# Keys reordered to token rows by VectorE block transposes and a DRAM round trip, replacing the TensorE transposes in the chunk loop

A Trainium2 kernel in raw Bass, reviewed for correctness before it was run.

## The reference

~~~python
import jax, jax.numpy as jnp
from jax import lax
import numpy as np
D_MODEL = 1024
BATCH = 1
SEQ = 4096
DEPTH = 1
D_MIX = D_MODEL
D_POOL = D_MIX // 2
D_MLSTM = D_MIX - D_POOL
POOL_WINDOWS = (2, 4, 8, 16)
N_POOL_GROUPS = len(POOL_WINDOWS)
POOL_GROUP_DIM = D_POOL // N_POOL_GROUPS
N_HEADS = 4
HEAD_DIM = D_MLSTM // N_HEADS
CONV_WIDTH = 4
CHUNK = 128
EPS = 1e-6
OFF_U = 0
OFF_ZP = OFF_U + D_POOL
OFF_Q = OFF_ZP + D_POOL
OFF_K = OFF_Q + D_MLSTM
OFF_V = OFF_K + D_MLSTM
OFF_O = OFF_V + D_MLSTM
OFF_ZM = OFF_O + D_MLSTM
OFF_G = OFF_ZM + D_MLSTM
D_IN_PROJ = OFF_G + 2 * N_HEADS
kernel_name = "hymba_pool_mlstm_adaln_block"
def rms_norm(x, g):
    xf = x.astype(jnp.float32)
    y = xf * lax.rsqrt(jnp.mean(xf * xf, axis=-1, keepdims=True) + EPS)
    return (y * g.astype(jnp.float32)).astype(x.dtype)
def causal_pool_mixer(u, w_pool, ls_pool):
    B, S, _ = u.shape
    ug = u.astype(jnp.float32).reshape(B, S, N_POOL_GROUPS, POOL_GROUP_DIM)
    cs = jnp.cumsum(ug, axis=1)
    pos = jnp.arange(1, S + 1, dtype=jnp.float32)
    outs = []
    for g, w in enumerate(POOL_WINDOWS):
        c_g = cs[:, :, g]
        lag = jnp.pad(c_g[:, :S - w], ((0, 0), (w, 0), (0, 0)))
        mean = (c_g - lag) / jnp.minimum(pos, float(w))[None, :, None]
        outs.append(mean - ug[:, :, g])
    pooled = jnp.stack(outs, axis=2)
    y = jnp.einsum('bsgc,gcd->bsgd', pooled, w_pool.astype(jnp.float32))
    y = y.reshape(B, S, D_POOL) * ls_pool.astype(jnp.float32)
    return y.astype(u.dtype)
def causal_depthwise_conv(x, w, b):
    S = x.shape[1]
    xp = jnp.pad(x, ((0, 0), (CONV_WIDTH - 1, 0), (0, 0)))
    y = b
    for j in range(CONV_WIDTH):
        y = y + w[j] * xp[:, j:j + S]
    return y
def _mlstm_chunk_step(carry, inp):
    C, n, m = carry
    q, k, v, ig, lf = inp
    L = q.shape[2]
    b = jnp.cumsum(lf, axis=-1)
    causal = jnp.tril(jnp.ones((L, L), dtype=bool))
    d_log = jnp.where(causal, b[..., :, None] - b[..., None, :] + ig[..., None, :], -jnp.inf)
    inter_log = b + m[..., None]
    m_t = jnp.maximum(inter_log, jnp.max(d_log, axis=-1))
    dmat = jnp.exp(d_log - m_t[..., None])
    inter = jnp.exp(inter_log - m_t)
    s = jnp.einsum('bhtd,bhsd->bhts', q, k) * dmat
    num = jnp.einsum('bhts,bhsd->bhtd', s, v) + inter[..., None] * jnp.einsum('bhvd,bhtd->bhtv', C, q)
    den = jnp.sum(s, axis=-1) + inter * jnp.einsum('bhd,bhtd->bht', n, q)
    h = num / jnp.maximum(jnp.abs(den), jnp.exp(-m_t))[..., None]
    b_last = b[..., -1]
    w_log = b_last[..., None] - b + ig
    m_new = jnp.maximum(b_last + m, jnp.max(w_log, axis=-1))
    w = jnp.exp(w_log - m_new[..., None])
    decay = jnp.exp(b_last + m - m_new)
    C_new = decay[..., None, None] * C + jnp.einsum('bhs,bhsv,bhsd->bhvd', w, v, k)
    n_new = decay[..., None] * n + jnp.einsum('bhs,bhsd->bhd', w, k)
    return (C_new, n_new, m_new), h
def _to_chunks(a):
    B, S = a.shape[:2]
    a = a.reshape((B, S // CHUNK, CHUNK) + a.shape[2:])
    return jnp.swapaxes(jnp.moveaxis(a, 1, 0), 2, 3)
def mlstm_chunkwise(q, k, v, ig, lf):
    B, S, H, dh = q.shape
    f32 = jnp.float32
    k = k / jnp.sqrt(jnp.asarray(dh, f32)).astype(k.dtype)
    xs = tuple(_to_chunks(a.astype(f32)) for a in (q, k, v, ig, lf))
    carry0 = (jnp.zeros((B, H, dh, dh), f32), jnp.zeros((B, H, dh), f32), jnp.zeros((B, H), f32))
    _, hs = lax.scan(_mlstm_chunk_step, carry0, xs)
    hs = jnp.moveaxis(jnp.swapaxes(hs, 2, 3), 0, 1)
    return hs.reshape(B, S, H, dh)
def setup_inputs(seed: int = 0) -> dict:
    key = jax.random.key(seed)
    ks = jax.random.split(key, 16)
    nrm = jax.random.normal
    f32 = jnp.float32
    x = nrm(ks[0], (BATCH, SEQ, D_MODEL), f32)
    c = nrm(ks[1], (BATCH, D_MODEL), f32)
    norm_g = 1.0 + 0.02 * nrm(ks[2], (DEPTH, D_MODEL), f32)
    w_ada = 0.5 * D_MODEL ** -0.5 * nrm(ks[3], (DEPTH, D_MODEL, 3 * D_MODEL), f32)
    b_ada = 0.01 * nrm(ks[4], (DEPTH, 3 * D_MODEL), f32)
    w_in = D_MODEL ** -0.5 * nrm(ks[5], (DEPTH, D_MODEL, D_IN_PROJ), f32)
    b_igate = 0.1 * nrm(ks[6], (DEPTH, N_HEADS), f32)
    b_fgate = jnp.linspace(3.0, 6.0, N_HEADS, dtype=f32)[None, :] + 0.1 * nrm(ks[7], (DEPTH, N_HEADS), f32)
    b_gates = jnp.concatenate([b_igate, b_fgate], axis=-1)
    conv_w = 0.5 * nrm(ks[8], (DEPTH, CONV_WIDTH, 2 * D_MLSTM), f32)
    conv_b = 0.02 * nrm(ks[9], (DEPTH, 2 * D_MLSTM), f32)
    w_pool = POOL_GROUP_DIM ** -0.5 * nrm(ks[10], (DEPTH, N_POOL_GROUPS, POOL_GROUP_DIM, POOL_GROUP_DIM), f32)
    ls_pool = 1.0 + 0.1 * nrm(ks[11], (DEPTH, D_POOL), f32)
    mh_norm_g = 1.0 + 0.02 * nrm(ks[12], (DEPTH, D_MLSTM), f32)
    w_out = D_MIX ** -0.5 * nrm(ks[13], (DEPTH, D_MIX, D_MODEL), f32)
    final_g = 1.0 + 0.02 * nrm(ks[14], (D_MODEL,), f32)
    return {"x": x, "c": c, "norm_g": norm_g, "w_ada": w_ada, "b_ada": b_ada,
            "w_in": w_in, "b_gates": b_gates, "conv_w": conv_w, "conv_b": conv_b,
            "w_pool": w_pool, "ls_pool": ls_pool, "mh_norm_g": mh_norm_g,
            "w_out": w_out, "final_g": final_g}
def reference(x, c, norm_g, w_ada, b_ada, w_in, b_gates, conv_w, conv_b,
              w_pool, ls_pool, mh_norm_g, w_out, final_g):
    B, S, _ = x.shape
    for l in range(DEPTH):
        mod = jax.nn.silu(c) @ w_ada[l] + b_ada[l]
        shift, scale, gate = jnp.split(mod, 3, axis=-1)
        h = rms_norm(x, norm_g[l]) * (1.0 + scale[:, None, :]) + shift[:, None, :]
        proj = h @ w_in[l]
        u = proj[..., OFF_U:OFF_ZP]
        z_pool = proj[..., OFF_ZP:OFF_Q]
        pool_out = causal_pool_mixer(u, w_pool[l], ls_pool[l]) * jax.nn.silu(z_pool)
        qk = jax.nn.silu(causal_depthwise_conv(proj[..., OFF_Q:OFF_V], conv_w[l], conv_b[l]))
        q = qk[..., :D_MLSTM].reshape(B, S, N_HEADS, HEAD_DIM)
        k = qk[..., D_MLSTM:].reshape(B, S, N_HEADS, HEAD_DIM)
        v = proj[..., OFF_V:OFF_O].reshape(B, S, N_HEADS, HEAD_DIM)
        o_gate = jax.nn.sigmoid(proj[..., OFF_O:OFF_ZM])
        z_mlstm = proj[..., OFF_ZM:OFF_G]
        gates = (proj[..., OFF_G:] + b_gates[l]).astype(jnp.float32)
        ig = gates[..., :N_HEADS]
        lf = jax.nn.log_sigmoid(gates[..., N_HEADS:])
        hm = mlstm_chunkwise(q, k, v, ig, lf)
        hm = hm * lax.rsqrt(jnp.mean(hm * hm, axis=-1, keepdims=True) + EPS)
        hm = hm.reshape(B, S, D_MLSTM) * mh_norm_g[l].astype(jnp.float32)
        mlstm_out = hm.astype(x.dtype) * o_gate * jax.nn.silu(z_mlstm)
        mix = jnp.concatenate([pool_out, mlstm_out], axis=-1)
        x = x + gate[:, None, :] * (mix @ w_out[l])
    return rms_norm(x, final_g)
_drawn_inputs = setup_inputs
def setup_inputs(seed=0):
    import zlib
    import numpy as np
    out = dict(_drawn_inputs(seed))
    spreads = {}
    factors = {'norm_g': 8.0,
     'b_ada': 8.0,
     'conv_b': 64.0,
     'ls_pool': 3.945,
     'mh_norm_g': 64.0,
     'final_g': 8.827,
     'conv_w': 3.968}
    for name, (base, spread) in spreads.items():
        noise = np.random.default_rng([zlib.crc32(name.encode()), seed]).standard_normal(out[name].shape)
        drawn = base * np.exp(spread * noise) if base else spread * noise
        out[name] = __import__('jax').numpy.asarray(drawn.astype(out[name].dtype))
    for name, factor in factors.items():
        out[name] = (out[name] * factor).astype(out[name].dtype)
    return out
~~~

## The kernel before

This version passed the check below.

Parts that the change does not touch are left out, as marked.

~~~python
from contextlib import ExitStack
import numpy as np
import concourse.bass as bass
from concourse import mybir
F32 = mybir.dt.float32
F32R = mybir.dt.float32r
BF16 = mybir.dt.bfloat16
ALU = mybir.AluOpType
ACT = mybir.ActivationFunctionType
AX = mybir.AxisListType
P = 128
D = 1024
KT = D // P
SEQ = 4096
BLK = 512
NB = SEQ // BLK
NC = BLK // P
NH = 4
CW = 4
WINDOWS = (2, 4, 8, 16)
EPS = 1e-6
OFF_U, OFF_ZP, OFF_Q, OFF_K, OFF_V, OFF_O, OFF_ZM, OFF_G = (512 * i for i in range(8))
QK_SCALE = 1.0 / (4.0 * float(np.sqrt(float(P))))
BIG = 1e38
HALO = 16
RING = 8
LOW = 5
V_UNITS = KT
V_HELD = 4
UNITS = V_UNITS + 2 * 24
TILE_UNITS = V_UNITS + 32
ADA_SUMMED = 5
TASKS = 32
TANHS = 20
SCO_FULLS = 4
S_USES = 1 + SCO_FULLS
B_USES = 5
SLOT = 1152
WV = 512 + 8
V_LO = SLOT // 2
PREPS = 8
WOUT_TILE = 7
DVE_STEPS = 78
C_NG, C_C, C_BA, C_CW, C_CB, C_LS, C_MG, C_END = 0, 8, 16, 40, 72, 80, 84, 88
K_ID, K_TRI, K_BIG, K_END = 0, 128, 256, 384
K_COR = 15 * NH
TASK = {}
# ... lines 48 to 53 left out
SCO = {("qk", j): j + 1 for j in range(NC)}
TILES = [(n, i) for n in ("q", "k", "z", "o") for i in range(4)] + [(n, i) for i in range(4) for n in ("u", "zp")]
TANH_TILES = TILES[:16] + [("zp", i) for i in range(4)]
OFFSET = {"q": OFF_Q, "k": OFF_K, "z": OFF_ZM, "o": OFF_O, "u": OFF_U, "zp": OFF_ZP}
# ... lines 58 to 62 left out
SLOT_UNITS = [[m for m in range(UNITS) if slot(m) == s] for s in range(RING)]
SLOT_LOADS = [len(u) for u in SLOT_UNITS]
RANK = {m: n for u in SLOT_UNITS for n, m in enumerate(u)}
# ... lines 66 to 70 left out
U_UNITS = [unit0("u", g) + half for g in range(4) for half in range(2)]
RAW_UNITS = [m for m in range(UNITS) if m not in U_UNITS]
RAW_NO = {m: n for n, m in enumerate(RAW_UNITS)}
KEEP_FIRST = [m for m in RAW_UNITS if m not in range(V_UNITS + 16, V_UNITS + 32)]
KEEP_SECOND = list(range(V_UNITS + 16, V_UNITS + 32))
KEEP_ORDER = KEEP_FIRST + KEEP_SECOND
FOLD_TILE = 7
def build(nc, x, c, norm_g, w_ada, b_ada, w_in, b_gates, conv_w, conv_b, w_pool, ls_pool, mh_norm_g,
# ... lines 79 to 82 left out
    with ExitStack() as ctx:
        def sb(name, shape, dt=F32):
            return ctx.enter_context(nc.sbuf_tensor("sb_" + name, shape, dt))
        def bank(name):
            return ctx.enter_context(nc.psum_tensor("ps_" + name, [P, 512], F32))
        def sem(name):
            return ctx.enter_context(nc.semaphore(name))
# ... lines 90 to 99 left out
        w_kept = nc.dram_tensor("w_kept", [UNITS, P, SLOT], F32, kind="Internal").ap()
# ... lines 101 to 107 left out
        tanh = sb("tanh", [P, BLK])
        halo_qk, halo_u = sb("halo_qk", [P, 8, CW - 1]), sb("halo_u", [P, NH, HALO])
        silu_zp = sb("silu_zp", [P, BLK])
        dmat_q_in = sb("dmat_q_in", [P, 2, NH, P])
        dmat, q_in = dmat_q_in[:, 0, :, :], dmat_q_in[:, 1, :, :]
        k_w = sb("k_w", [P, NH, P])
        hm = sb("hm", [P, NH, P])
        cmem = sb("cmem", [P, NH, P + 1])
        x_in = sb("x_in", [P, 2, D])
        x_res = sb("x_res", [P, 2, D])
        full = [dmat, k_w]
        normed = qT[:, :, :].rearrange("p (a h) n -> p a (h n)", a=2)
        junk = tanh[:, :].bitcast(BF16)
# ... lines 121 to 130 left out
        ones = sb("ones", [P, 1])
        g_pre = sb("g_pre", [P, NC, 8])
        g_abs, g_e, lf = sb("g_abs", [P, 16]), sb("g_e", [P, 16]), sb("lf", [P, 16])
        b_cum = sb("b_cum", [P, 32])
        a_pad, same_row = sb("a_pad", [P, 32]), sb("same_row", [P, P])
        inter_row = silu_zp[0:16, 0:P]
        aT, cmax, mp_diag = silu_zp[0:16, 0:P], silu_zp[0:16, P:2 * P], silu_zp[0:16, 2 * P:2 * P + 16]
        diag = sb("diag", [P, 16])
        m_prev, m_last = sb("m_prev", [P, 20]), sb("m_last", [P, 16])
        mp_col = sb("mp_col", [16, 1])
        m_row = sb("m_row", [P, P])
        m_row_all, inter_row_all = sb("m_row_all", [P, BLK]), sb("inter_row_all", [P, BLK])
        hm_kept = nc.dram_tensor("hm_kept", [2, P, BLK], F32, kind="Internal").ap()
        rows_kept = nc.dram_tensor("rows_kept", [2, 16, P], F32, kind="Internal").ap()
        expo = sb("expo", [P, 3, 16])
        den_rden = sb("den_rden", [P, 2, NH])
        den, rden = den_rden[:, 0, :], den_rden[:, 1, :]
        h_sq, h_var, h_rs = sb("h_sq", [P, NH]), sb("h_var", [P, NH]), sb("h_rs", [P, NH])
        x_sq, x_var, x_rs = sb("x_sq", [P, 8]), sb("x_var", [P, 8]), sb("x_rs", [P, 8])
        o_sq, o_var, o_rs = sb("o_sq", [P, 2]), sb("o_var", [P, 2]), sb("o_rs", [P, 2])
        mhalf = sb("mhalf", [P, NH])
        acc = [bank("acc0"), bank("acc1")]
        sco = bank("sco")
        bro = bank("bro")
        num = [bank("num0"), bank("num1")]
        kv = [bank("kv0"), bank("kv1")]
        turned = [num[0], num[1], num[0], num[1], acc[0], acc[1], acc[0], acc[1]]
        v_left = [kv[j // 2][:, 256 * (j % 2):256 * (j % 2) + 256] for j in range(NC)]
        v_right = [sco, bro, num[0], num[1]]
        x_turned_to = [kT[:, 0:2, :, :].rearrange("p c (h b) t -> p (c h) b t", b=2),
                       dmat_q_in[:, :, :, :].rearrange("p a (h b) t -> p (a h) b t", b=2)]
        x_sums_at = [bro[:, 0:NC]] * 3 + [kv[1][:, 384:384 + NC]]
        conv = [acc_cv[:, HALO:], hm[:, :, :].rearrange("p h t -> p (h t)")]
        fold_raw = [dmat[:, :, :].rearrange("p h t -> p (h t)"), x_in[:, 0, 0:512]]
        fold_turned = k_w
        ident, tri, bigm = cst[:, K_ID:K_ID + P], cst[:, K_TRI:K_TRI + P], cst[:, K_BIG:K_BIG + P]
        cst_loaded, par_loaded, misc_loaded = sem("cst_loaded"), sem("par_loaded"), sem("misc_loaded")
        rows_zeroed, mhalf_ready = sem("rows_zeroed"), sem("mhalf_ready")
        fg_loaded = sem("fg_loaded")
        ada_loaded, gate_loaded = [sem(f"ada_loaded{g}") for g in range(8)], [sem(f"gate_loaded{k}") for k in range(KT)]
        modulated = sem("modulated")
        ada_summed, ada_used = sem("ada_summed"), sem("ada_used")
        gate_step, gate_summed = sem("gate_step"), sem("gate_summed")
        wout_loaded = [sem(f"wout_loaded{k}") for k in range(KT)]
        wout_scaled, wout_hi_done, wout_lo_done = sem("wout_scaled"), sem("wout_hi_done"), sem("wout_lo_done")
        w_loaded = [sem(f"w_loaded{i}") for i in range(RING)]
        w_hi_done, w_lo_done, w_used = sem("w_hi_done"), sem("w_lo_done"), sem("w_used")
# ... lines 178 to 185 left out
        g_pre_ready, g_abs_done, g_ln_done, lf_ready = sem("g_pre_ready"), sem("g_abs_done"), sem("g_ln_done"), sem("lf_ready")
        g_exp_done = sem("g_exp_done")
        a_ready, diag_ready, m_ready = sem("a_ready"), sem("diag_ready"), sem("m_ready")
        inter_row_ready, expo_ready, expo_done = sem("inter_row_ready"), sem("expo_ready"), sem("expo_done")
        rows_kept_done = sem("rows_kept_done")
        m_row_loaded, inter_row_loaded = sem("m_row_loaded"), sem("inter_row_loaded")
        m_row_read, q_in_ready = sem("m_row_read"), sem("q_in_ready")
        fold_loaded = [sem("fold_loaded0"), sem("fold_loaded1")]
        fold_T, fold_T_copied, fold_mm = sem("fold_T"), sem("fold_T_copied"), sem("fold_mm")
        fold_hi, fold_lo = sem("fold_hi"), sem("fold_lo")
        fold_kept = [sem("fold_kept0"), sem("fold_kept1")]
        y_ready = sem("y_ready")
        hm_turned, hm_kept_done, hm_loaded, hm_mixed = (
            sem("hm_turned"), sem("hm_kept_done"), sem("hm_loaded"), sem("hm_mixed"))
        bro_full, bro_free = sem("bro_full"), sem("bro_free")
        sco_full, sco_free = sem("sco_full"), sem("sco_free")
        acc_full = sem("acc_full")
        acc_free = [sem("acc_free0"), sem("acc_free1")]
        v_done, v_copied_act, v_copied_dve = sem("v_done"), sem("v_copied_act"), sem("v_copied_dve")
        shifted_free, conv_done = sem("shifted_free"), sem("conv_done")
        tanh_ready, qk_ready, o_tanh = sem("tanh_ready"), sem("qk_ready"), sem("o_tanh")
        pooled_ready, k_T, d_exp, k_w_ready = sem("pooled_ready"), sem("k_T"), sem("d_exp"), sem("k_w_ready")
        num_done, kv_done, h_ready, c_done = sem("num_done"), sem("kv_done"), sem("h_ready"), sem("c_done")
        h_sq_done, h_var_done, h_rs_done, hm_ready = sem("h_sq_done"), sem("h_var_done"), sem("h_rs_done"), sem("hm_ready")
        y_hi, y_lo, m_hi, m_lo = sem("y_hi"), sem("y_lo"), sem("m_hi"), sem("m_lo")
        res_loaded = [sem("res_loaded0"), sem("res_loaded1")]
        stored = [sem("stored0"), sem("stored1")]
        o_sq_done, o_var_done, o_rs_done, o_ready = (
            sem("o_sq_done"), sem("o_var_done"), sem("o_rs_done"), sem("o_ready"))
        dve_step = sem("dve_step")
        block = ctx.enter_context(nc.Block())
        gate_sum = x_in[:, 1, :]
        w_in_v = w_in[0].rearrange("(k p) n -> p k n", p=P)
        w_ada_v = w_ada[0].rearrange("(k p) n -> p k n", p=P)
        def reach(eng, sem, value):
            if not (isinstance(value, int) and value <= 0):
                eng.wait_ge(sem, value)
# ... lines 223 to 241 left out
        def both(t, m):
            n, width = (V_LO, WV) if m % UNITS < V_UNITS else (512, 512)
            return t[:, 0:2 * n].rearrange("p (h n) -> p h n", n=n)[:, :, 0:width]
        def chunk(j):
            return slice(P * j, P * j + P)
        def x_count(nb, c):
# ... lines 248 to 257 left out
        def _(sp):
# ... lines 259 to 295 left out
            def load_x(nb, c):
                if c >= 2 or nb > 1:
                    sp.wait_ge(x_turned, (nb - 1) * NC + c - 1)
                else:
                    sp.wait_ge(x_T, PREPS)
                tokens = x[0, bass.ds(nb * BLK + c * P, P), :].rearrange("(j r) (k q n) -> r k j q n", r=32, q=4, n=32)
                for q in range(4):
                    dst = x_in[32 * q:32 * q + 32, c % 2, :].rearrange("r (k j n) -> r k j n", k=KT, j=NC)
                    sp.dma_start(dst, tokens[:, :, :, q, :]).then_inc(x_loaded[c % 2], 16)
            def load_res(b, j):
                reach(sp, o_ready, b * NC + (j - 1))
                sp.dma_start(x_res[:, j % 2, :], x[0, bass.ds(b * BLK + j * P, P), :]).then_inc(res_loaded[j % 2], 16)
            def keep_hm(b, j):
                sp.wait_ge(hm_turned, b * NC + (j + 1))
                sp.dma_start(hm_kept[j % 2].rearrange("p (h n) -> p h n", h=NH), kT[:, j, :, :]).then_inc(hm_kept_done, 16)
            def load_hm(b, j):
                sp.wait_ge(hm_kept_done, 16 * (b * NC + (j + 1)))
                squares = hm_kept[j % 2].rearrange("(t c) (h d r) -> c h t d r", c=32, h=NH, r=32)
                for d in range(4):
                    dst = kT[32 * d:32 * d + 32, j, :, :].rearrange("c h (t r) -> c h t r", r=32)
                    sp.dma_start(dst, squares[:, :, :, d, :]).then_inc(hm_loaded, 16)
            def store(b, j):
                sp.wait_ge(o_ready, b * NC + (j + 1))
                sp.dma_start(out[0, bass.ds(b * BLK + j * P, P), :], normed[:, j % 2, :]).then_inc(stored[j % 2], 16)
            sp.dma_start(cst[:, :], consts[:, 0:K_END]).then_inc(cst_loaded, 16)
            rows = hm[:, 0, :]
            sp.wait_ge(rows_zeroed, 1)
            for at, src in ((C_NG, norm_g[0].rearrange("(t p) -> t p", p=P)), (C_C, c[0].rearrange("(t p) -> t p", p=P)),
# ... lines 324 to 327 left out
                            (C_MG, mh_norm_g[0].rearrange("(t p) -> t p", p=P))):
                sp.dma_start(rows[at:at + src.shape[0], :], src).then_inc(par_loaded, 16)
            def load_ada(g):
                half, pair = g % 2, g // 2
# ... lines 332 to 365 left out
            def one_block(b, last, first=False, second=False):
# ... lines 367 to 370 left out
                for m in range(V_UNITS if first else LOW, UNITS):
# ... lines 372 to 395 left out
                                kept_wait(before(m))
                            load_w(b, m)
                    else:
                        load_w(b, m)
                    if m in wout_units:
                        load_wout(wout_units[m])
                    if m == 46 and first:
                        sp.wait_ge(gate_bc, 1)
                        sp.wait_ge(fold_T, 2 * NH)
                    if m == (46 if first else 42) and not last:
                        load_x(b + 1, 0)
                        load_x(b + 1, 1)
                    if m in (50, 54):
                        keep_hm(b, (m - 50) // 4)
                    if m in (51, 55):
                        load_hm(b, (m - 51) // 4)
                    if m == 50:
                        load_res(b, 0)
                        load_res(b, 1)
                if first:
                    for m in range(UNITS - 4, UNITS):
                        if m in RAW_NO:
                            keep_w(m)
                    for m in range(UNITS - LOW, UNITS):
                        if m in RAW_NO:
# ... lines 421 to 449 left out
        def _(pe):
# ... lines 451 to 461 left out
            pe.wait_ge(par_loaded, 16 * 7)
            pe.transpose(acc[0][:, 0:P], hm[:, 0, :], ident).then_inc(par_T, 1)
            def ada(s):
                for g in (2 * s, 2 * s + 1):
# ... lines 466 to 496 left out
            def one_block(b, last_block, first=False, second=False):
# ... lines 498 to 578 left out
                def fold_product(f):
# ... lines 580 to 582 left out
                    for i in range(4):
                        last = pe.matmul(num[1][:, chunk(i)], fold_turned[:, i, :], wpool[:, f // 2, :], start=True, stop=True)
                    last.then_inc(fold_mm, 1)
                for t, (name, i) in enumerate(TILES[:16]):
                    tile(name, i)
# ... lines 588 to 594 left out
                    if t == 2:
                        bro_wait(2)
                        pe.wait_ge(a_ready, b + 1)
                        pe.transpose(bro[0:32, chunk(0)], a_pad[:, :], ident).then_inc(bro_full, 1)
                    if t == 4:
                        bro_wait(3)
                        pe.wait_ge(diag_ready, b + 1)
                        pe.matmul(bro[:, 0:16], col(ones, 0), diag[:, :], start=True, stop=True).then_inc(bro_full, 1)
                    if t == 6:
                        bro_wait(4)
                        pe.wait_ge(m_ready, b + 1)
                        pe.transpose(bro[:, chunk(0)], m_row[:, :], ident).then_inc(bro_full, 1)
                    if first and 0 <= t - FOLD_TILE - 1 < 2 * NH:
                        fold_product(t - FOLD_TILE - 1)
                    if first and 0 <= t - FOLD_TILE < 2 * NH:
                        fold_transposed(t - FOLD_TILE)
                def heads_to_scores(j):
                    if j == 0:
                        pe.wait_ge(qk_ready, b * 8 + 8)
                        pe.wait_ge(v_copied_act, b + 1)
                        pe.wait_ge(v_copied_dve, b + 1)
                    reach(pe, sco_free, b * S_USES + SCO["qk", j])
                    for h in range(NH):
                        last = pe.matmul(sco[:, chunk(h)], kT[:, j, h, :], qT[:, h, chunk(j)], start=True, stop=True)
                    last.then_inc(sco_full, 1)
                def keys_transposed(j):
                    if first and j == 0:
                        pe.wait_ge(wout_scaled, KT)
                    reach(pe, c_done, b * NC + j)
                    for h in range(NH):
                        last = pe.transpose(kv[1][:, chunk(h)], kT[:, j, h, :], ident)
                    last.then_inc(k_T, 1)
                def numerator_and_update(j):
                    if first and j == 0:
                        pe.wait_ge(fold_lo, 2 * NH)
                    pe.wait_ge(sco_free, b * S_USES + (SCO["qk", j] + 1))
                    pe.wait_ge(q_in_ready, b * NC + (j + 1))
                    reach(pe, h_ready, b * NC + j)
                    for h in range(NH):
                        dst = num[h // 2][:, 129 * (h % 2):129 * (h % 2) + 129]
                        pe.matmul(dst, dmat[:, h, :], v[:, j, h, :], start=True, stop=False)
                        last = pe.matmul(dst, q_in[:, h, :], cmem[:, h, :], start=False, stop=True)
                    last.then_inc(num_done, 1)
                    pe.wait_ge(k_w_ready, b * NC + (j + 1))
                    for h in range(NH):
                        last = pe.matmul(kv[h // 2][:, 129 * (h % 2):129 * (h % 2) + 129], k_w[:, h, :], v[:, j, h, :],
                                         start=True, stop=True)
                    last.then_inc(kv_done, 1)
                for j in range(NC):
                    heads_to_scores(j)
                    tile("u", j)
                    keys_transposed(j)
                    tile("zp", j)
                    numerator_and_update(j)
                    if j >= 2 and not last_block:
                        x_sums(b + 1, j - 2)
                def out_m(i):
                    j, cols = i // 2, slice(512 * (i % 2), 512 * (i % 2) + 512)
                    dst = acc_wait("out", i)
                    if first and i == 0:
                        pe.wait_ge(wout_lo_done, KT)
                    if i % 2 == 0:
                        pe.wait_ge(m_lo, b * NC + (j + 1))
                    for h in range(NH):
                        split3(dst[:, :], mixm_hi[:, j % 2, h, :], mixm_lo[:, j % 2, h, :],
                               wo_hi[:, NH + h, cols], wo_lo[:, NH + h, cols], h == 0, False)
                def out_p(i):
# ... lines 662 to 665 left out
                    for g in range(NH):
                        last = split3(dst[:, :], mixp_hi[:, g, chunk(j)], mixp_lo[:, g, chunk(j)],
                                      wo_hi[:, g, cols], wo_lo[:, g, cols], False, g == NH - 1)
                    last.then_inc(acc_full, 1)
# ... lines 670 to 682 left out
        def _(act):
# ... lines 684 to 720 left out
            def hi_first(i):
                c, half = i % NC, i // NC
                act.wait_ge(h_full, i + 1)
                act.activation(hT_hi[:, 4 * half:4 * half + 4, chunk(c)], full[i % 2][:, :, :], ACT.Copy).then_inc(h_hi, 1)
            for half in range(2):
                for c in (2 * half, 2 * half + 1):
# ... lines 727 to 736 left out
            def wout_high(k):
                act.wait_ge(wout_scaled, k + 1)
                act.activation(wo_hi[:, k, :], wo_raw[:, k, :], ACT.Copy).then_inc(wout_hi_done, 1)
            def one_block(b, last_block, first=False, second=False):
# ... lines 741 to 785 left out
                def exponents():
                    act.wait_ge(expo_ready, b + 1)
                    act.activation(expo[:, :, :], expo[:, :, :], ACT.Exp, scale=-1.0).then_inc(expo_done, 1)
                def fold_turn(f):
                    act.wait_ge(fold_T, f + 1)
                    if f:
                        act.wait_ge(fold_mm, f)
                    act.activation(fold_turned[:, :, :], num[0][:, :].rearrange("p (k n) -> p k n", n=P),
                                   ACT.Copy).then_inc(fold_T_copied, 1)
# ... lines 795 to 804 left out
                def fold_high(f):
                    act.wait_ge(fold_mm, f + 1)
                    if f >= 2:
                        act.wait_ge(fold_kept[f % 2], 32 * (f // 2))
                    act.activation(mixm_hi[:, f % 2, :, :], num[1][:, :].rearrange("p (k n) -> p k n", n=P),
                                   ACT.Copy).then_inc(fold_hi, 1)
                for t, (name, i) in enumerate(TILES[:16]):
# ... lines 812 to 817 left out
                    if name in "qk":
# ... lines 819 to 834 left out
                        tanh_wait(t)
                        act.activation(tanh[:, :], conv[t % 2], ACT.Tanh, scale=0.5).then_inc(tanh_ready, 1)
                        if first and t > WOUT_TILE:
                            wout_high(t - WOUT_TILE - 1)
# ... lines 839 to 866 left out
                if first:
                    keep_fold(2 * NH - 1)
                def squares(j):
                    act.wait_ge(h_ready, b * NC + (j + 1))
                    for h in range(NH):
                        last = act.activation(junk[:, chunk(h)], hm[:, h, :], ACT.Square, accum_out=h_sq[:, h:h + 1])
                    last.then_inc(h_sq_done, 1)
                def y_high(g):
# ... lines 875 to 879 left out
                def m_high(j):
# ... lines 881 to 883 left out
                    elif first:
                        act.wait_ge(fold_kept[j], 32 * NH)
                    act.activation(mixm_hi[:, j % 2, :, :], oz[:, :, chunk(j)], ACT.Copy).then_inc(m_hi, 1)
                for j in range(NC):
                    m = unit0("u", j) + 4
                    if j > 0:
                        squares(j - 1)
                    act.wait_ge(m_row_read, b * NC + (j + 1))
                    if j < NC - 1:
                        load_m_row(j + 1)
                    for h in range(NH):
                        last = act.activation(dmat[:, h, :], dmat[:, h, :], ACT.Exp, scale=-1.0,
                                              bias=a_pad[:, NH * j + h:NH * j + h + 1])
                    last.then_inc(d_exp, 1)
                    if first and m < UNITS:
                        split_w(m)
                    src, free = acc_wait("u", j)
                    if j > 0:
                        act.wait_ge(pooled_ready, b * NH + j)
                    else:
                        act.wait_ge(shifted_free, b * 8 + 8)
                    act.activation(shifted[:, 0, HALO:], src[:, :], ACT.Copy).then_inc(free, 1)
                    if first and m < UNITS:
                        split_w(m + 1)
                    if j > 0:
                        y_high(j - 1)
                    if j >= 2:
                        m_high(j - 2)
                    if first and m + 2 < UNITS:
                        split_w(m + 2)
                    reach(act, h_sq_done, b * NC + j)
                    if j >= 2 and not last_block:
                        prep_sq(b + 1, j - 2)
                        act.wait_ge(x_sq_done, (b + 1) * NC + (j - 1))
# ... lines 918 to 1041 left out
        def _(dve):
            V = nc.vector
# ... lines 1044 to 1169 left out
            def wout_scale(k):
# ... lines 1171 to 1173 left out
                for n in range(2):
                    s = slice(512 * n, 512 * n + 512)
                    last = V.tensor_tensor(wo_raw[:, k, s], wo_raw[:, k, s], kv[n][:, :], ALU.mult)
                last.then_inc(wout_scaled, 1)
                did(wout_scaled, k + 1)
            def wout_low(k):
# ... lines 1180 to 1193 left out
            def one_block(b, last_block, first=False):
# ... lines 1195 to 1235 left out
                def running_max():
                    in_turn()
                    bro_read(2)
                    V.tensor_copy(aT, bro[0:16, chunk(0)]).then_inc(bro_free, 1)
                    dve.wait_ge(bro_free, b * B_USES + 3)
                    step(V.tensor_tensor_scan(cmax, aT, aT, -3.0e38, ALU.max, ALU.max))
                    in_turn()
                    V.tensor_scalar(diag[0:16, :], ident[0:16, 0:16], cmax[:, P - 1:P], None, ALU.mult).then_inc(diag_ready, 1)
                    did(diag_ready, b + 1)
                def maxima():
# ... lines 1246 to 1266 left out
                def exponents():
                    in_turn()
                    bro_read(4)
                    V.tensor_tensor(expo[:, 0, :], b_cum[:, 0:16], bro[:, 0:16], ALU.add).then_inc(bro_free, 1)
                    dve.wait_ge(bro_free, b * B_USES + 5)
                    V.tensor_copy(m_prev[:, 0:NH], m_prev[:, 16:20]).then_inc(expo_ready, 1)
                    did(expo_ready, b + 1)
                gates_read()
                for t, (name, i) in enumerate(TILES[:16]):
                    in_turn()
                    if name in "qk":
                        sh = shifted[:, t % 2, :]
                        tap = [par[:, C_CW + 8 * n + t:C_CW + 8 * n + t + 1] for n in range(CW)]
                        step(V.tensor_copy(sh[:, HALO - 3:HALO], halo_qk[:, t, :]))
                        dve.wait_ge(acc_free[t % 2], b * (TASKS // 2) + (t // 2 + 1))
                        for n in (2, 1, 0):
                            in_turn()
                            ins = V.scalar_tensor_tensor(conv[t % 2], sh[:, HALO - 3 + n:HALO - 3 + n + BLK], tap[n],
                                                         conv[t % 2], ALU.mult, ALU.add)
                            if n:
                                step(ins)
                            else:
                                ins.then_inc(conv_done, 1)
                                did(conv_done, b * 8 + (t + 1))
                        V.tensor_copy(halo_qk[:, t, :], sh[:, HALO + BLK - 3:HALO + BLK]).then_inc(shifted_free, 1)
                        dve.wait_ge(tanh_ready, b * TANHS + (t + 1))
                        dve.wait_ge(conv_done, b * 8 + (t + 1))
                        if t == 0:
                            for i2 in range(2):
                                reach(dve, stored[i2], 16 * 2 * b)
                        if name == "q":
                            V.scalar_tensor_tensor(qT[:, i, :], tanh[:, :], 1.0, conv[t % 2], ALU.add,
                                                   ALU.mult).then_inc(qk_ready, 1)
                        else:
                            V.scalar_tensor_tensor(kT[:, :, i, :], by_chunk(tanh[:, :]), 1.0, by_chunk(conv[t % 2]), ALU.add,
                                                   ALU.mult).then_inc(qk_ready, 1)
                        did(qk_ready, b * 8 + (t + 1))
                    elif name == "z":
                        src, free = acc_wait(name, i)
                        dve.wait_ge(tanh_ready, b * TANHS + (t + 1))
                        V.scalar_tensor_tensor(oz[:, i, :], tanh[:, :], 1.0, src[:, :], ALU.add, ALU.mult).then_inc(free, 1)
                        did(free, b * (TASKS // 2) + (TASK[name, i] // 2 + 1))
                    else:
                        src, free = acc_wait(name, i)
                        dve.wait_ge(tanh_ready, b * TANHS + (t + 1))
                        V.tensor_tensor(oz[:, i, :], tanh[:, :], oz[:, i, :], ALU.mult).then_inc(free, 1)
                        did(free, b * (TASKS // 2) + (TASK[name, i] // 2 + 1))
                    if t == 0:
                        log_gates()
                    if first and t < 2:
                        sum_gate(6 + t)
                    if t == 2:
                        running_max()
                    if t == 4:
                        maxima()
                    if t == 6:
                        exponents()
                    if first and t > WOUT_TILE and t - WOUT_TILE <= KT:
                        wout_low(t - WOUT_TILE - 1)
                    if first and 0 <= t - WOUT_TILE < KT:
# ... lines 1327 to 1334 left out
                if first:
                    in_turn()
                    dve.wait_ge(fg_loaded, 16)
                def rows(t):
                    return t.unsqueeze(2).broadcast_to([P, t.shape[1], P])
                def heads(j):
# ... lines 1341 to 1343 left out
                    for q in range(2):
                        n = slice(NH * j + 2 * q, NH * j + 2 * q + 2)
                        step(V.scalar_tensor_tensor(den[:, 2 * q:2 * q + 2].unsqueeze(2), pairs[q][:, :, P:P + 1], -1.0,
                                                    expo[:, 0, n].unsqueeze(2), ALU.mult, ALU.max))
                    in_turn()
                    for q in range(2):
# ... lines 1350 to 1359 left out
                def update_c(j):
                    in_turn()
                    dve.wait_ge(kv_done, b * NC + (j + 1))
                    for h in range(NH):
                        last = V.scalar_tensor_tensor(cmem[:, h, :], cmem[:, h, :], expo[:, 2, NH * j + h:NH * j + h + 1],
                                                      kv[h // 2][:, 129 * (h % 2):129 * (h % 2) + 129], ALU.mult, ALU.add)
                    last.then_inc(c_done, 1)
                    did(c_done, b * NC + (j + 1))
                def head_var(j):
# ... lines 1369 to 1372 left out
                def head_norm(j):
                    dve.wait_ge(h_rs_done, b * NC + (j + 1))
                    in_turn()
                    V.tensor_tensor(hm[:, :, :], hm[:, :, :], rows(h_rs[:, :]), ALU.mult).then_inc(hm_ready, 1)
                    did(hm_ready, b * NC + (j + 1))
                def head_turn(j):
                    in_turn()
                    V.transpose(kT[:, j, :, :], hm[:, :, :]).then_inc(hm_turned, 1)
                    did(hm_turned, b * NC + (j + 1))
                def y_mixed(g):
# ... lines 1383 to 1392 left out
                def m_mixed(j):
                    in_turn()
                    dve.wait_ge(hm_loaded, 64 * (b * NC + (j + 1)))
                    V.tensor_tensor(oz[:, :, chunk(j)], kT[:, j, :, :], oz[:, :, chunk(j)], ALU.mult).then_inc(hm_mixed, 1)
                    did(hm_mixed, b * NC + (j + 1))
                def m_low(j):
# ... lines 1399 to 1403 left out
                def windows(g):
# ... lines 1405 to 1419 left out
                    V.scalar_tensor_tensor(acc_cv[:, HALO:], src[:, HALO:], 1.0 / WINDOWS[g], sh[:, HALO:], ALU.mult,
                                           ALU.subtract).then_inc(pooled_ready, 1)
                    did(pooled_ready, b * NH + (g + 1))
                dve.wait_ge(expo_done, b + 1)
                for j in range(NC):
# ... lines 1425 to 1436 left out
                    in_turn()
                    dve.wait_ge(sco_full, b * SCO_FULLS + SCO["qk", j])
                    dve.wait_ge(d_exp, b * NC + (j + 1))
                    V.scalar_tensor_tensor(dmat[:, :, :].rearrange("p h t -> p (h t)"), sco[:, :], QK_SCALE,
                                           dmat[:, :, :].rearrange("p h t -> p (h t)"), ALU.mult,
                                           ALU.mult).then_inc(sco_free, 1)
                    did(sco_free, b * S_USES + (SCO["qk", j] + 1))
                    in_turn()
                    dve.wait_ge(inter_row_loaded, 16 * (b * NC + (j + 1)))
                    V.scalar_tensor_tensor(q_in[:, :, :], qT[:, :, chunk(j)], QK_SCALE,
                                           inter_row_all[:, :].rearrange("p (h t) -> p h t", t=P), ALU.mult,
                                           ALU.mult).then_inc(q_in_ready, 1)
                    did(q_in_ready, b * NC + (j + 1))
                    if j > 0:
                        head_norm(j - 1)
                    if j == 3 and not last_block:
                        prep_var(b + 1, 0)
                    in_turn()
                    dve.wait_ge(k_T, b * NC + (j + 1))
                    V.tensor_tensor(k_w[:, :, :], kv[1][:, :].rearrange("p (h d) -> p h d", d=P),
                                    rows(expo[:, 1, NH * j:NH * j + NH]), ALU.mult).then_inc(k_w_ready, 1)
                    did(k_w_ready, b * NC + (j + 1))
                    if j > 0:
                        head_turn(j - 1)
                        y_low(j - 1)
                    windows(j)
                    if j == 2:
                        m_low(0)
                    in_turn()
                    src, free = acc_wait("zp", j)
                    dve.wait_ge(tanh_ready, b * TANHS + (17 + j))
                    V.scalar_tensor_tensor(silu_zp[:, :], tanh[:, :], 1.0, src[:, :], ALU.add, ALU.mult).then_inc(free, 1)
                    did(free, b * (TASKS // 2) + (TASK["zp", j] // 2 + 1))
                    y_mixed(j)
                def add_residual(i):
                    j, s = i // 2, slice(512 * (i % 2), 512 * (i % 2) + 512)
                    in_turn()
                    src, free = acc_wait("out", i)
# ... lines 1475 to 1484 left out
                def out_norm(j):
                    in_turn()
                    dve.wait_ge(o_rs_done, b * NC + (j + 1))
                    reach(dve, stored[j % 2], 16 * (b * 2 + j // 2))
                    V.scalar_tensor_tensor(normed[:, j % 2, :], x_res[:, j % 2, :], o_rs[:, j % 2:j % 2 + 1], fg[:, :],
                                           ALU.mult, ALU.mult).then_inc(o_ready, 1)
# ... lines 1491 to 1533 left out
INPUTS = ("x", "c", "norm_g", "w_ada", "b_ada", "w_in", "b_gates", "conv_w", "conv_b", "w_pool", "ls_pool",
          "mh_norm_g", "w_out", "final_g")
def constants():
    s, t = np.arange(P)[:, None], np.arange(P)[None, :]
    cor = [w / np.minimum(np.arange(1, 16), w) for w in WINDOWS]
    parts = [np.eye(P), s <= t, np.where(s > t, BIG, 0.0), np.tile(np.concatenate(cor), (P, 1))]
    return np.concatenate([np.asarray(a, np.float32) for a in parts], axis=1)
def kernel(**inputs):
# ... lines 1542 to 1546 left out
    args = [nc.dram_tensor(n, a.shape, mybir.dt.from_np(a.dtype), kind="ExternalInput").ap() for n, a in arrays.items()]
    out = nc.dram_tensor("out", arrays["x"].shape, F32, kind="ExternalOutput").ap()
# ... lines 1549 to 1552 left out
~~~

## The change

The change takes the per-chunk key transposes off TensorE and out of PSUM bank kv[1]. During the four z tiles VectorE transposes each head's keys in 32×32 squares into idle conv and shift buffers. The sync queue stores the squares to `keys_kept` in token order and loads one chunk back at a time, the first into `k_w` and later ones into the slice of `kT` whose scores are done. VectorE then scales the loaded keys by the chunk weights as before.

~~~diff
--- before.py
+++ after.py
@@ -139,8 +139,9 @@
         m_prev, m_last = sb("m_prev", [P, 20]), sb("m_last", [P, 16])
         mp_col = sb("mp_col", [16, 1])
         m_row = sb("m_row", [P, P])
         m_row_all, inter_row_all = sb("m_row_all", [P, BLK]), sb("inter_row_all", [P, BLK])
+        keys_kept = nc.dram_tensor("keys_kept", [BLK, NH, P], F32, kind="Internal").ap()
         hm_kept = nc.dram_tensor("hm_kept", [2, P, BLK], F32, kind="Internal").ap()
         rows_kept = nc.dram_tensor("rows_kept", [2, 16, P], F32, kind="Internal").ap()
         expo = sb("expo", [P, 3, 16])
         den_rden = sb("den_rden", [P, 2, NH])
@@ -160,8 +161,9 @@
         x_turned_to = [kT[:, 0:2, :, :].rearrange("p c (h b) t -> p (c h) b t", b=2),
                        dmat_q_in[:, :, :, :].rearrange("p a (h b) t -> p (a h) b t", b=2)]
         x_sums_at = [bro[:, 0:NC]] * 3 + [kv[1][:, 384:384 + NC]]
         conv = [acc_cv[:, HALO:], hm[:, :, :].rearrange("p h t -> p (h t)")]
+        keys_squared = [conv[1], conv[0], shifted[:, 0, HALO:], shifted[:, 1, HALO:]]
         fold_raw = [dmat[:, :, :].rearrange("p h t -> p (h t)"), x_in[:, 0, 0:512]]
         fold_turned = k_w
         ident, tri, bigm = cst[:, K_ID:K_ID + P], cst[:, K_TRI:K_TRI + P], cst[:, K_BIG:K_BIG + P]
         cst_loaded, par_loaded, misc_loaded = sem("cst_loaded"), sem("par_loaded"), sem("misc_loaded")
@@ -194,8 +196,9 @@
         fold_T, fold_T_copied, fold_mm = sem("fold_T"), sem("fold_T_copied"), sem("fold_mm")
         fold_hi, fold_lo = sem("fold_hi"), sem("fold_lo")
         fold_kept = [sem("fold_kept0"), sem("fold_kept1")]
         y_ready = sem("y_ready")
+        keys_turned, keys_kept_done, keys_loaded = sem("keys_turned"), sem("keys_kept_done"), sem("keys_loaded")
         hm_turned, hm_kept_done, hm_loaded, hm_mixed = (
             sem("hm_turned"), sem("hm_kept_done"), sem("hm_loaded"), sem("hm_mixed"))
         bro_full, bro_free = sem("bro_full"), sem("bro_free")
         sco_full, sco_free = sem("sco_full"), sem("sco_free")
@@ -203,9 +206,9 @@
         acc_free = [sem("acc_free0"), sem("acc_free1")]
         v_done, v_copied_act, v_copied_dve = sem("v_done"), sem("v_copied_act"), sem("v_copied_dve")
         shifted_free, conv_done = sem("shifted_free"), sem("conv_done")
         tanh_ready, qk_ready, o_tanh = sem("tanh_ready"), sem("qk_ready"), sem("o_tanh")
-        pooled_ready, k_T, d_exp, k_w_ready = sem("pooled_ready"), sem("k_T"), sem("d_exp"), sem("k_w_ready")
+        pooled_ready, d_exp, k_w_ready = sem("pooled_ready"), sem("d_exp"), sem("k_w_ready")
         num_done, kv_done, h_ready, c_done = sem("num_done"), sem("kv_done"), sem("h_ready"), sem("c_done")
         h_sq_done, h_var_done, h_rs_done, hm_ready = sem("h_sq_done"), sem("h_var_done"), sem("h_rs_done"), sem("hm_ready")
         y_hi, y_lo, m_hi, m_lo = sem("y_hi"), sem("y_lo"), sem("m_hi"), sem("m_lo")
         res_loaded = [sem("res_loaded0"), sem("res_loaded1")]
@@ -304,8 +307,24 @@
                     sp.dma_start(dst, tokens[:, :, :, q, :]).then_inc(x_loaded[c % 2], 16)
             def load_res(b, j):
                 reach(sp, o_ready, b * NC + (j - 1))
                 sp.dma_start(x_res[:, j % 2, :], x[0, bass.ds(b * BLK + j * P, P), :]).then_inc(res_loaded[j % 2], 16)
+            def keep_keys(b, h):
+                sp.wait_ge(keys_turned, b * NH + (h + 1))
+                squares = keys_kept[:, h, :].rearrange("(n b) (d a) -> d b n a", b=32, a=32)
+                for d in range(4):
+                    sp.dma_start(squares[d], keys_squared[h][32 * d:32 * d + 32, :].rearrange("b (n a) -> b n a", a=32)).then_inc(
+                        keys_kept_done, 16)
+            def load_keys(b, j):
+                dst = k_w[:, :, :]
+                if j == 0:
+                    sp.wait_ge(keys_kept_done, 256 * (b + 1))
+                    if b == 0:
+                        sp.wait_ge(fold_mm, 2 * NH)
+                else:
+                    sp.wait_ge(sco_full, b * SCO_FULLS + j)
+                    dst = kT[:, j - 1, :, :]
+                sp.dma_start(dst, keys_kept[P * j:P * j + P, :, :]).then_inc(keys_loaded, 16)
             def keep_hm(b, j):
                 sp.wait_ge(hm_turned, b * NC + (j + 1))
                 sp.dma_start(hm_kept[j % 2].rearrange("p (h n) -> p h n", h=NH), kT[:, j, :, :]).then_inc(hm_kept_done, 16)
             def load_hm(b, j):
@@ -404,8 +423,12 @@
                         sp.wait_ge(fold_T, 2 * NH)
                     if m == (46 if first else 42) and not last:
                         load_x(b + 1, 0)
                         load_x(b + 1, 1)
+                    if m in (33, 35, 37, 39):
+                        keep_keys(b, (m - 33) // 2)
+                    if m in (41, 45, 49, 53):
+                        load_keys(b, (m - 41) // 4)
                     if m in (50, 54):
                         keep_hm(b, (m - 50) // 4)
                     if m in (51, 55):
                         load_hm(b, (m - 51) // 4)
@@ -616,15 +639,8 @@
                     reach(pe, sco_free, b * S_USES + SCO["qk", j])
                     for h in range(NH):
                         last = pe.matmul(sco[:, chunk(h)], kT[:, j, h, :], qT[:, h, chunk(j)], start=True, stop=True)
                     last.then_inc(sco_full, 1)
-                def keys_transposed(j):
-                    if first and j == 0:
-                        pe.wait_ge(wout_scaled, KT)
-                    reach(pe, c_done, b * NC + j)
-                    for h in range(NH):
-                        last = pe.transpose(kv[1][:, chunk(h)], kT[:, j, h, :], ident)
-                    last.then_inc(k_T, 1)
                 def numerator_and_update(j):
                     if first and j == 0:
                         pe.wait_ge(fold_lo, 2 * NH)
                     pe.wait_ge(sco_free, b * S_USES + (SCO["qk", j] + 1))
@@ -635,16 +651,17 @@
                         pe.matmul(dst, dmat[:, h, :], v[:, j, h, :], start=True, stop=False)
                         last = pe.matmul(dst, q_in[:, h, :], cmem[:, h, :], start=False, stop=True)
                     last.then_inc(num_done, 1)
                     pe.wait_ge(k_w_ready, b * NC + (j + 1))
+                    if first and j == 0:
+                        pe.wait_ge(wout_scaled, KT)
                     for h in range(NH):
                         last = pe.matmul(kv[h // 2][:, 129 * (h % 2):129 * (h % 2) + 129], k_w[:, h, :], v[:, j, h, :],
                                          start=True, stop=True)
                     last.then_inc(kv_done, 1)
                 for j in range(NC):
                     heads_to_scores(j)
                     tile("u", j)
-                    keys_transposed(j)
                     tile("zp", j)
                     numerator_and_update(j)
                     if j >= 2 and not last_block:
                         x_sums(b + 1, j - 2)
@@ -901,8 +918,9 @@
                     if j > 0:
                         act.wait_ge(pooled_ready, b * NH + j)
                     else:
                         act.wait_ge(shifted_free, b * 8 + 8)
+                        act.wait_ge(keys_kept_done, 256 * (b + 1))
                     act.activation(shifted[:, 0, HALO:], src[:, :], ACT.Copy).then_inc(free, 1)
                     if first and m < UNITS:
                         split_w(m + 1)
                     if j > 0:
@@ -1310,8 +1328,12 @@
                         src, free = acc_wait(name, i)
                         dve.wait_ge(tanh_ready, b * TANHS + (t + 1))
                         V.tensor_tensor(oz[:, i, :], tanh[:, :], oz[:, i, :], ALU.mult).then_inc(free, 1)
                         did(free, b * (TASKS // 2) + (TASK[name, i] // 2 + 1))
+                    if 8 <= t < 12:
+                        in_turn()
+                        V.transpose(keys_squared[t - 8].rearrange("p (c n) -> p c n", n=P), kT[:, :, t - 8, :]).then_inc(keys_turned, 1)
+                        did(keys_turned, b * NH + (t - 7))
                     if t == 0:
                         log_gates()
                     if first and t < 2:
                         sum_gate(6 + t)
@@ -1451,15 +1473,16 @@
                         head_norm(j - 1)
                     if j == 3 and not last_block:
                         prep_var(b + 1, 0)
                     in_turn()
-                    dve.wait_ge(k_T, b * NC + (j + 1))
-                    V.tensor_tensor(k_w[:, :, :], kv[1][:, :].rearrange("p (h d) -> p h d", d=P),
-                                    rows(expo[:, 1, NH * j:NH * j + NH]), ALU.mult).then_inc(k_w_ready, 1)
+                    dve.wait_ge(keys_loaded, 16 * (b * NC + (j + 1)))
+                    V.tensor_tensor(k_w[:, :, :], kT[:, j - 1, :, :] if j else k_w[:, :, :], rows(expo[:, 1, NH * j:NH * j + NH]), ALU.mult).then_inc(k_w_ready, 1)
                     did(k_w_ready, b * NC + (j + 1))
                     if j > 0:
                         head_turn(j - 1)
                         y_low(j - 1)
+                    if j == 0:
+                        dve.wait_ge(keys_kept_done, 256 * (b + 1))
                     windows(j)
                     if j == 2:
                         m_low(0)
                     in_turn()
~~~

## The check

The check is the build for the chip, then a run in the instruction-level simulator with its race detector on. The run must end, and the outputs must be finite and agree with the reference within bounds. The ways it can end:

A. it passes
B. a data race: two accesses to the same memory (SBUF, PSUM or DRAM) that nothing orders, a PSUM bank conflict among them
C. a semaphore race: a wait that different increments can meet, or an increment or clear that is not ordered with a wait and can change what the wait sees
D. deadlock or hang: instructions wait on each other for ever, whether the build finds the cycle, the simulator stops, or the run times out
E. NaN or inf turns up in an output or on the way
F. wrong values: finite, but they differ from the reference by more than the check allows
G. a read of memory that was never written or still holds another tile's data, or an access out of bounds
H. the build refuses the kernel: no space, an operand or instruction that the hardware rules do not allow, or a check of the builder such as low-precision accumulation
I. the chip stops the program with an error

## The review, before the run

**Layout.** Square (d, n) puts dim 32d+a, token 32n+b at partition 32d+b, column 32n+a. `"(n b) (d a) -> d b n a"` sends that element to token row 32n+b, dim 32d+a. Loading `keys_kept[P * j:P * j + P, :, :]` gives [token, head, dim], the same as the old transpose. Values are copied in fp32, so numerics do not move.

**Staging buffers.** `keys_squared` is `hm`, `acc_cv`, `shifted[0]` and `shifted[1]`. Their last conv uses are at t = 7, 6, 6 and 7; the overwrites come at t = 8 to 11, after VectorE has waited for `tanh_ready`. The next writers are the ACT copy into `shifted[:, 0]`, `windows(0)`, and `heads(0)` in trip j=1. The two new `keys_kept_done` waits cover them. Safe.

**`keys_kept_done`.** There are 4 heads × 4 DMAs × 16 = 256 per block, and every wait asks for the whole `256 * (b + 1)`. The next block's stores come after those waits. Safe, and so is reuse of the DRAM tensor.

**Lost `c_done` wait on PE.** `cmem` and the kv banks were protected by `keys_transposed`. `update_c(j-1)` is not in the visible loop tail, so it should sit in the hidden lines opening trip j. VectorE's `in_turn` chain then makes `q_in_ready` and `k_w_ready` imply it. The `wout_scaled` wait moved in front of the first kv write. Closed.

**`kT` slices.** `load_keys(j)` writes `kT[:, j-1]` after `sco_full` shows that the scores of j-1 have been read. VectorE reads the slice for `k_w(j)` before `head_turn(j-1)` overwrites it. Safe.

**`k_w`.** The earlier readers are the previous block's kv matmuls, ordered through `update_c(3)` and `keys_turned`. In block 0 they are the fold products, ordered by `fold_mm >= 8`. That wait holds SP at m = 41 until PE tile 15. It would hang if a fold load that PE needs were issued by SP after m = 41; those lines are not visible. Units 38 and 39, which tile 15 needs, are already loaded by then.

**`keys_loaded`: least trusted.** All four loads of a block raise one semaphore by 16, and VectorE waits for intermediate totals: `dve.wait_ge(keys_loaded, 16 * (b * NC + (j + 1)))`.

- Load 0 is issued at m = 41.
- Load 1, at m = 45, waits only for `sp.wait_ge(sco_full, b * SCO_FULLS + j)`, which is 4b+1.
- `heads_to_scores(0)` needs `qk_ready`, the v copies and `sco_free`. None of these depends on load 0 having landed or on VectorE having passed its wait for 16(4b+1).

Loads 0 and 1 can therefore be in flight together, and the first wait can be met by a mixture, for example 10 increments from load 0 and 6 from load 1. VectorE would then scale a `k_w` that is only partly filled.

In block 0 the window is narrow in time as well. Load 0 is released by the last fold product, and PE goes straight on to the scores that release load 1.

The same holds for loads 1 and 2. Load 2 waits for the scores of chunk 1, which imply that load 0 was consumed but not load 1. Load 3 follows `hm_turned` for chunk 0 and the scores of chunk 2, which imply load 1.

The Trainium skill's DMA page ("DMA: Bandwidth & Descriptors") states that completion is not FIFO per issuing engine, and asks for one semaphore per in-flight slot. Sharing the SP queue does not close the gap.

The other recurring loads visible here avoid this: `x_loaded`, `res_loaded`, `stored` and `fold_kept` are pairs whose reuse waits for the consumer. The new loads have neither a pair nor such a wait. A race detector should object to the semaphore even if the simulated timing delivers load 0 first.

**Build.** No SBUF is added, there are two more semaphores net, and the DMA patterns have three dimensions. The shape of the block transpose already exists for `hm`. No trouble expected.

Chances: A 0.23, B 0.09, C 0.52, D 0.10, E 0.01, F 0.02, G 0.01, H 0.02, I 0.00.

Forecast: C

## The result

The version failed with a semaphore race.

~~~text
SemaphoreRace: DVE (I-15533) waits for semaphore $211 keys_loaded >= 80, which can be met by SP (I-572) (incremented it to 80) and also by SP (I-601) (incremented it to 96): on hardware the wait may pass after either.
~~~

## The repair

A later version passed the same check. Against the failing version:

~~~diff
--- before.py
+++ after.py
@@ -191,19 +191,20 @@
         inter_row_ready, expo_ready, expo_done = sem("inter_row_ready"), sem("expo_ready"), sem("expo_done")
         rows_kept_done = sem("rows_kept_done")
         m_row_loaded, inter_row_loaded = sem("m_row_loaded"), sem("inter_row_loaded")
         m_row_read, q_in_ready = sem("m_row_read"), sem("q_in_ready")
         fold_loaded = [sem("fold_loaded0"), sem("fold_loaded1")]
         fold_T, fold_T_copied, fold_mm = sem("fold_T"), sem("fold_T_copied"), sem("fold_mm")
         fold_hi, fold_lo = sem("fold_hi"), sem("fold_lo")
         fold_kept = [sem("fold_kept0"), sem("fold_kept1")]
         y_ready = sem("y_ready")
-        keys_turned, keys_kept_done, keys_loaded = sem("keys_turned"), sem("keys_kept_done"), sem("keys_loaded")
+        keys_turned, keys_kept_done, keys_loaded = (
+            sem("keys_turned"), sem("keys_kept_done"), [sem("keys_loaded0"), sem("keys_loaded1")])
         hm_turned, hm_kept_done, hm_loaded, hm_mixed = (
             sem("hm_turned"), sem("hm_kept_done"), sem("hm_loaded"), sem("hm_mixed"))
         bro_full, bro_free = sem("bro_full"), sem("bro_free")
         sco_full, sco_free = sem("sco_full"), sem("sco_free")
         acc_full = sem("acc_full")
         acc_free = [sem("acc_free0"), sem("acc_free1")]
         v_done, v_copied_act, v_copied_dve = sem("v_done"), sem("v_copied_act"), sem("v_copied_dve")
         shifted_free, conv_done = sem("shifted_free"), sem("conv_done")
         tanh_ready, qk_ready, o_tanh = sem("tanh_ready"), sem("qk_ready"), sem("o_tanh")
@@ -317,19 +318,19 @@
             def load_keys(b, j):
                 dst = k_w[:, :, :]
                 if j == 0:
                     sp.wait_ge(keys_kept_done, 256 * (b + 1))
                     if b == 0:
                         sp.wait_ge(fold_mm, 2 * NH)
                 else:
                     sp.wait_ge(sco_full, b * SCO_FULLS + j)
                     dst = kT[:, j - 1, :, :]
-                sp.dma_start(dst, keys_kept[P * j:P * j + P, :, :]).then_inc(keys_loaded, 16)
+                sp.dma_start(dst, keys_kept[P * j:P * j + P, :, :]).then_inc(keys_loaded[j % 2], 16)
             def keep_hm(b, j):
                 sp.wait_ge(hm_turned, b * NC + (j + 1))
                 sp.dma_start(hm_kept[j % 2].rearrange("p (h n) -> p h n", h=NH), kT[:, j, :, :]).then_inc(hm_kept_done, 16)
             def load_hm(b, j):
                 sp.wait_ge(hm_kept_done, 16 * (b * NC + (j + 1)))
                 squares = hm_kept[j % 2].rearrange("(t c) (h d r) -> c h t d r", c=32, h=NH, r=32)
                 for d in range(4):
                     dst = kT[32 * d:32 * d + 32, j, :, :].rearrange("c h (t r) -> c h t r", r=32)
                     sp.dma_start(dst, squares[:, :, :, d, :]).then_inc(hm_loaded, 16)
@@ -1468,19 +1469,19 @@
                     V.scalar_tensor_tensor(q_in[:, :, :], qT[:, :, chunk(j)], QK_SCALE,
                                            inter_row_all[:, :].rearrange("p (h t) -> p h t", t=P), ALU.mult,
                                            ALU.mult).then_inc(q_in_ready, 1)
                     did(q_in_ready, b * NC + (j + 1))
                     if j > 0:
                         head_norm(j - 1)
                     if j == 3 and not last_block:
                         prep_var(b + 1, 0)
                     in_turn()
-                    dve.wait_ge(keys_loaded, 16 * (b * NC + (j + 1)))
+                    dve.wait_ge(keys_loaded[j % 2], 16 * (b * 2 + (j // 2 + 1)))
                     V.tensor_tensor(k_w[:, :, :], kT[:, j - 1, :, :] if j else k_w[:, :, :], rows(expo[:, 1, NH * j:NH * j + NH]), ALU.mult).then_inc(k_w_ready, 1)
                     did(k_w_ready, b * NC + (j + 1))
                     if j > 0:
                         head_turn(j - 1)
                         y_low(j - 1)
                     if j == 0:
                         dve.wait_ge(keys_kept_done, 256 * (b + 1))
                     windows(j)
                     if j == 2:
~~~

## Why

The fault is one semaphore that counts four loads per block, of which neighbours can overlap. Every `load_keys` ends in `.then_inc(keys_loaded, 16)`. VectorE waits for intermediate totals with `dve.wait_ge(keys_loaded, 16 * (b * NC + (j + 1)))`.

The numbers in the message fit this. With NC = 4, a wait for 80 is 16 × 5, so b = 1 and j = 0. Five loads bring the count to 80, and the fifth is `load_keys(1, 0)`. The sixth, `load_keys(1, 1)`, brings it to 96. The two SP instructions in the message are these two loads.

The wait protects the read of `k_w`, which load 0 fills. Load 1 fills `kT[:, 0]`. For the wait to be sound, load 1 must not start until VectorE has passed it, or until load 0 is known to have landed. Neither holds:

1. SP issues load 0 at m = 41, after all of the block's `keys_kept_done`.
2. SP goes on and reaches load 1 at m = 45. Its own wait is `sp.wait_ge(sco_full, b * SCO_FULLS + j)`, here 5.
3. `heads_to_scores(0)` raises `sco_full`. It waits for `qk_ready`, the two v copies and `sco_free`, none of which depends on this block's increments of `keys_loaded`.
4. Both loads may therefore be in flight while VectorE waits for 80, and increments from either can complete that count.

The pattern repeats for loads 1 and 2. Load 2 needs the scores of chunk 1. In PE order these follow `numerator_and_update(0)` and its wait on `k_w_ready`, so load 0 has been consumed, but nothing says so of load 1. Load 3 likewise implies load 1. Only neighbouring loads are unordered in the lines shown.

The repair uses that fact. `keys_loaded` becomes a pair, the load raises `keys_loaded[j % 2]`, and the wait becomes `16 * (b * 2 + (j // 2 + 1))`. Each semaphore now takes two loads per block: 0 and 2 on one, 1 and 3 on the other. The wait totals are 2b+1 and 2b+2 times 16, which agrees.

On one semaphore, load 2 cannot be issued before VectorE has used load 0, through `k_w_ready` and PE program order. Load 3 cannot be issued before load 1 is used, for the same reason. Across blocks, load 0 waits for `keys_kept_done`, which needs that block's `keys_turned`. VectorE raises that after its previous block's chunk loop.

Only one load per semaphore is ever unconsumed, so the full count again means that this load has landed. This cures the fault rather than silencing the check. The three changed places belong together, and no other line was touched.

The evidence does not settle why the message names block 1 and not block 0, which has the same wait structure in the lines shown. Lines of SP's loop are left out, and block 0 has an extra wait on `fold_mm`. Nor is it shown whether the simulated values were right in the failing run. An alternative, making each load wait for `k_w_ready` of the previous chunk, would also order the pairs but could cost overlap; not run.

## On a chip

Yes, it could do harm: the DMA page of the Trainium skill says completion is not FIFO per issuing engine, and reports stale data on trn2 when two DMAs in flight shared one semaphore. VectorE could then scale a `k_w` or `kT` slice that is only partly filled, giving wrong state updates without an error. No chip run is shown, and how often the timing would allow it is not known.

## The review in hindsight

The review named the right fault and letter. The deciding step was to ask what releases load 1, and to find that "None of these depends on load 0 having landed or on VectorE having passed its wait for 16(4b+1)." It also worked out which neighbouring loads overlap and which alternate ones do not. That is why a pair of semaphores is enough for these loads.

One supporting sentence is too broad: "The other recurring loads visible here avoid this: `x_loaded`, `res_loaded`, `stored` and `fold_kept` are pairs whose reuse waits for the consumer." The listing also shows `hm_loaded` and `inter_row_loaded`, each a single semaphore waited on at intermediate totals, in a version that passed. A single semaphore is therefore not the sign of the fault. The sign is that the next load's issue is ordered neither after the previous load's consumer nor after the point where that load is known to have landed. The review's main argument rests on that order, so its conclusion stands.

The remark that the window in block 0 is narrow was not confirmed. The message reports block 1, and nothing shown explains the choice.

## What to carry to other kernels

When a change adds a series of DMAs that raise one semaphore and a consumer that waits for partial totals, ask for each wait whether any later DMA on that semaphore can be issued before that wait has passed. Issue order on one queue does not close the gap, because DMA completions are not FIFO. If only neighbouring DMAs can overlap, two alternating semaphores can separate their counts; recount the totals per semaphore. Then check that every reuse of a semaphore, across loop trips too, is ordered after the consumer of its previous use, or is issued only once that use is known to have landed.
